# A change to a kernel

A Trainium2 kernel in raw Bass. Each change is traced through the code before it is run; then its result is given, and at the end why.

## The inputs

From the reference program:

~~~python
D_MODEL = 1024
BATCH = 1
SEQ = 512
DEPTH = 1
MIX_WIDTH = D_MODEL
CONV_WIDTH = MIX_WIDTH // 2
CONV_GROUPS = 8
CONV_K = 3
RET_WIDTH = MIX_WIDTH - CONV_WIDTH
RET_HEADS = 4
RET_HEAD_DIM = RET_WIDTH // RET_HEADS
RET_CHUNK = 128
ROPE_BASE = 10000.0
D_FF = 4 * D_MODEL
NORM_EPS = 1e-6
IN_COLS = 3 * CONV_WIDTH + 4 * RET_WIDTH
HEAD_DIM = 64
N_FOX_HEADS = 8
N_DSA_HEADS = 8
N_IDX_HEADS = 4
IDX_DIM = 64
TOPK_MAX = 256
Q_BLOCK = 128
N_BUCKETS = 32
MAX_DISTANCE = 128
D_FF_2 = 4 * D_MODEL
EPS = 1e-6
FOX_W = N_FOX_HEADS * HEAD_DIM
DSA_W = N_DSA_HEADS * HEAD_DIM
SPLIT_SIZES = [
    FOX_W, FOX_W, FOX_W,
    N_FOX_HEADS,
    DSA_W, DSA_W, DSA_W,
    N_IDX_HEADS * IDX_DIM,
    IDX_DIM,
    N_IDX_HEADS,
    D_MODEL, D_MODEL,
]
D_IN = int(sum(SPLIT_SIZES))
SPLIT_POINTS = [int(v) for v in np.cumsum(SPLIT_SIZES)[:-1]]
_drawn_inputs = setup_inputs
def setup_inputs(seed=0):
    out = dict(first_inputs(seed))
    for name, value in second_inputs(seed + 1).items():
        if name != "x":
            out[name + "_2"] = value
    return out
def setup_inputs(seed=0):
    import zlib
    import numpy as np
    out = dict(_drawn_inputs(seed))
    spreads = {}
    factors = {'ret_norm_g': 2.887,
     'g_norm1_2': 5.156,
     'b_forget_2': 7.234,
     'g_norm2_2': 3.928,
     'g_final_2': 2.906}
    for name, (base, spread) in spreads.items():
        noise = np.random.default_rng([zlib.crc32(name.encode()), seed]).standard_normal(out[name].shape)
        drawn = base * np.exp(spread * noise) if base else spread * noise
        out[name] = __import__('jax').numpy.asarray(drawn.astype(out[name].dtype))
    for name, factor in factors.items():
        out[name] = (out[name] * factor).astype(out[name].dtype)
    return out
~~~

## The kernel

This version passes the check below. Parts that the changes do not touch are left out, as marked.

~~~python
from contextlib import ExitStack
import concourse.bass as bass
import numpy as np
from concourse import mybir
F32 = mybir.dt.float32
F32R = mybir.dt.float32r
BF16 = mybir.dt.bfloat16
ALU = mybir.AluOpType
ACT = mybir.ActivationFunctionType
P = 128
T = 512
NT = T // P
D = 1024
KC = D // P
QW = D // 2
NQ = QW // P
DFF = 4 * D
NF = DFF // D
HEADS = 8
HD = 64
IDX_HEADS = 4
TOPK = min(256, T // 4)
EPS = 1e-6
SLOTS = 4
AHEAD = 2
BUCKETS = 32
NREL = T + P
MASKED = -3.0e38
TAKEN = -3.4e38
SA, SB, TR, OU = 4, 5, 6, 7
# ... lines 31 to 41 left out
VAT = {}
# ... lines 43 to 46 left out
NVEC = _n
# ... lines 48 to 52 left out
MLPS = ["mlp", "mlp2"]
# ... lines 54 to 56 left out
TAT = {}
_n = 0
for _name, _cols in TABS:
    TAT[_name] = _n
    _n += _cols
NTAB = _n
SMALL = TAT["onehot"]
# ... lines 64 to 94 left out
def wait(eng, sem, n):
    if not isinstance(n, int) or n > 0:
        eng.wait_ge(sem, n)
class Stage:
    def __init__(self, before, n, k, dmas=()):
# ... lines 100 to 105 left out
    def turn(self, s, i):
        return self.base[s] + i
    def landed(self, s, i):
        return self.raws[s] + 16 * self.dmas[s] * (i + 1)
def build(nc, tab, x, norm1_g, w_in, conv_w, conv_norm_g, ret_norm_g, w_out, norm2_g, w_up, w_down,
# ... lines 111 to 121 left out
    st_idx = Stage(st_mlp, 1, 3, [1, 1, 3])
# ... lines 123 to 135 left out
    with ctx:
        def sb(name, shape, dt=F32, where=ctx):
            return where.enter_context(nc.sbuf_tensor(name, shape, dt))
        sems = {}
        def sem(name):
            if name not in sems:
                sems[name] = ctx.enter_context(nc.semaphore(name))
            return sems[name]
# ... lines 144 to 154 left out
        small = sb("small", [P, SMALL])
        ident = small[:, TAT["ident"]:TAT["ident"] + P]
        group64 = small[:, TAT["group64"]:TAT["group64"] + P]
        identb, causalb = sb("identb", [P, P], BF16), sb("causalb", [P, P], BF16)
        ones = sb("ones", [P, P])
        epsc, spare = sb("epsc", [P, 1]), sb("spare", [P, 1])
        vec = sb("vec", [P, NVEC])
# ... lines 162 to 165 left out
        bfor = sb("bfor", [HEADS, 1])
        rowsum, rinv, mneg = sb("rowsum", [P, 8]), sb("rinv", [P, 8]), sb("mneg", [P, 8])
        wtok = sb("wtok", [P, NT * IDX_HEADS])
        top8 = sb("top8", [P, 8])
        odd = ExitStack()
        probt_odd = sb("probt_odd", [P, TURNED], where=odd)
        prob_evens = sb("prob_evens", [P, 2, KEYROW], where=odd)
        odd.close()
        nt = sb("nt", [P, 3, T])
        nsq = sb("nsq", [P, 2, T])
        nrs = sb("nrs", [P, T])
# ... lines 177 to 185 stand in the diff
        start.close()
        acc = sb("acc", [P, 6 * D], where=one)
        mix = ExitStack()
        rope = sb("rope", [P, 2, T], where=mix)
        cosr, sinr = rope[:, 0, :], rope[:, 1, :]
        ccs = sb("ccs", [P, T], where=mix)
# ... lines 192 to 199 stand in the diff
        osb, sg, silu = sb("osb", [P, T], where=mix), sb("sg", [P, T], where=mix), sb("silu", [P, T], where=mix)
        prod, ycv = sb("prod", [P, T + 2], where=mix), sb("ycv", [P, T], where=mix)
        r1 = sb("r1", [P, T], where=mix)
        r1sq = qf
# ... lines 204 to 209 stand in the diff
        vtoks = sb("vtoks", [P, 2, NT, QW], where=merge)
        q_up, q_dn = sb("q_up", [P, 4, T], F32R, where=merge), sb("q_dn", [P, 4, T], F32R, where=merge)
        merge.close()
        m_hi, m_lo = sb("m_hi", [P, KC, T], F32R, where=two), sb("m_lo", [P, KC, T], F32R, where=two)
        keys_done = ExitStack()
        gates = sb("gates", [P, 4, T], where=keys_done)
        keys_done.close()
# ... lines 217 to 224 left out
        index = ExitStack()
# ... lines 226 to 236 left out
        ps = ctx.enter_context(nc.psum_tensor("ps", [P, 8, T], F32))
# ... lines 238 to 241 left out
        bank_free = [sem(f"bank_free{s}") for s in range(SLOTS)]
# ... lines 243 to 248 left out
        def _(sp):
# ... lines 250 to 266 left out
            def brow_copy():
                sp.wait_ge(sem("brow_read"), 2)
                sp.dma_start(bias_rows[:, 0:1, :],
                             bass.AP(fbrow[:].tensor, fbrow[:].offset, [fbrow[:].ap[0], [0, 1], [1, NREL]])
                             ).then_inc(sem("brow_out"), 16)
            def brow_spread(j):
                if j == 0:
                    sp.wait_ge(sem("brow_out"), 16)
                h = 2 * j * P * NREL
                sp.dma_start(bass.AP(bias_rows.tensor, h + NREL, [[P * NREL, 2], [NREL, P - 1], [1, NREL]]),
                             bass.AP(bias_rows.tensor, h, [[P * NREL, 2], [0, P - 1], [1, NREL]])
                             ).then_inc(sem("brow_out"), 16)
# ... lines 279 to 288 left out
            for name, n in VECS[1:]:
# ... lines 290 to 294 left out
                else:
# ... lines 296 to 313 stand in the diff
            def ada_load(q, d, i, b):
                sp.wait_ge(sem(f"ada_used{b}"), q * 4 + 2 * d + i + 1)
# ... lines 316 to 329 stand in the diff
                        load(st_mlp, s, q * 4 + i, (whole, cols(w_up, q * D + i * 4 * P + s * P)))
                        if s == 0:
                            ada_load(q, 0, i, 1)
                        if s == 2:
                            ada_load(q, i, 1 - i, 0)
                for i in range(2):
                    for s in range(4):
                        src = w_down.rearrange("(q k p) n -> q p k n", q=NF, p=P)[
                            ds(q, 1), :, :, ds(i * 4 * P + s * P, P)].rearrange("q p k n -> p (q k) n")
                        load(st_mlp, s, q * 4 + 2 + i, (whole, src))
                        if s == 0:
# ... lines 341 to 349 stand in the diff
            load(st_idx, 1, 0, (whole, cols(w_in_2, W2_QI + P)))
            load(st_idx, 2, 0, (lambda d: d[:, :, 0:HD], cols(w_in_2, W2_KI, HD)),
                 (lambda d: d[:, :, HD:HD + HEADS], cols(w_in_2, W2_F, HEADS)),
                 (lambda d: d[:, :, HD + 32:HD + 32 + IDX_HEADS], cols(w_in_2, W2_WI, IDX_HEADS)))
# ... lines 354 to 360 left out
                load(st_att, 1, g, (whole, cols(w_in_2, at_k + g % NQ * P)))
# ... lines 362 to 367 stand in the diff
                else:
                    src = bass.AP(bias_rows.tensor, P - 1 + 2 * (p - NQ) * P * NREL,
# ... lines 370 to 379 stand in the diff
            sp.wait_ge(sem("ada_ready"), 3)
            sp.dma_start(gate_vec.rearrange("(m p) -> p m", p=P), ada[:, 5 * KC:6 * KC], allow_slow_non_contiguous=True
                         ).then_inc(sem("forget_out"), 16)
            for g in range(1, 2 * NQ):
# ... lines 384 to 389 stand in the diff
                else:
                    load(st_bra, 2, m, (lambda d: d[:, 0:NQ, :], cols(w_branch_fox_2, m * P)),
                         (lambda d: d[:, NQ:KC, :], cols(w_branch_dsa_2, m * P)))
            with sp.Fori(0, KC // 4) as i:
# ... lines 394 to 397 left out
            for dst, src in ((gate_row, gate_vec), (gfin_row, g_final_2)):
                sp.dma_start(dst[:], bass.AP(src.tensor, src.offset, [[0, P], [1, D]])).then_inc(sem("rows_in"), 16)
# ... lines 400 to 414 left out
            sp.dma_start(out[0, KEYROW:T, QW:D], otok[:, NT - 1, QW:D]).then_inc(sem("out"), 16)
            sp.wait_ge(sem("out"), 16 * (NT + 1))
        @block.gpsimd
        def _(pool):
            for s in range(1, SLOTS):
                pool.sem_inc(lo_ready[s], 1)
            pool.memset(ones[:], 1.0).then_inc(sem("const"), 1)
            pool.memset(epsc[:], EPS).then_inc(sem("const"), 1)
# ... lines 423 to 446 left out
        def _(pe):
            def unit(st, s, i, r_hi, r_lo, chunk_ready=None, part=(0, KC), cols=P, ks=range(KC), bank=None,
                     opens=True, closes=True):
                bank = s if bank is None else bank
                if opens:
                    pe.wait_ge(lo_ready[s], st.turn(s, i) + 1)
                    wait(pe, bank_free[s], st.turn(s, i))
# ... lines 454 to 462 left out
                if closes:
                    last.then_inc(used[s], 1)
            def square_sum(name, between=None):
                pe.wait_ge(sem("total"), sums_before(name) + KC)
                pe.matmul(ps[:, SA, :], ones[:], nt[:, 2, :], start=True, stop=False)
                if between:
                    between()
# ... lines 470 to 484 stand in the diff
                    last = pe.matmul(ps[:, TR, 2 * i:2 * i + 2], nsq[:, (KC - 1) % 2, i * P:(i + 1) * P], gones[:],
                                     start=False, stop=(i == NT - 1))
                last.then_inc(sem("norm_sum"), 1)
# ... lines 488 to 509 left out
            pe.transpose(ps[:, KC - 1, 0:KC], vrow[0:KC, :], ident[0:KC, 0:KC]).then_inc(sem("gain_turned"), 1)
            def turn_chunks(c):
                pe.wait_ge(sem(f"x_in{c}"), 16)
                for m in (2 * c, 2 * c + 1):
# ... lines 514 to 517 left out
                    for i in range(NT):
                        last = turn_in(i, m)
# ... lines 520 to 530 stand in the diff
                    t = slice(b * P, (b + 1) * P)
                    last = pe.matmul(ps[:, SA, t], kf[:, t], qf[:, t], start=True, stop=True)
                last.then_inc(sem("ret_s"), 1)
                for b in range(NT - 1):
                    last = pe.transpose(ps[:, SB, b * P:(b + 1) * P], kf[:, b * P:(b + 1) * P], ident)
# ... lines 536 to 608 left out
            unit(st_ret, 0, 0, u_hi, u_lo, part=(0, 2), closes=False)
            pe.wait_ge(sem("x_ready"), KC)
            pe.wait_ge(sem("roots_spread"), NT)
            for i in range(NT):
# ... lines 613 to 622 stand in the diff
                ret(j, j - 1)
            def conv_sum(p):
                pe.wait_ge(sem("csq_ready"), p + 1)
                pe.matmul(ps[:, SB, :], group64, nsq[:, 1, :], start=True, stop=True
# ... lines 627 to 676 left out
            def ada_rows(n, at, opens=True, closes=True):
                for g in range(4):
                    j = 4 * n + g
                    last = pe.matmul(ps[32 * g:32 * g + 32, SB, :], pick[:, 32 - at:64 - at], acc[:, j * QW:(j + 1) * QW],
                                     start=opens, stop=closes)
                if closes:
                    last.then_inc(sem("ada_sum"), 1)
            def ada_turned(half):
                pe.wait_ge(sem("arow_ready"), half + 1)
                for b in range(4):
                    last = pe.transpose(ps[:, (OU, SB)[half], b * P:(b + 1) * P], adaw[:, half, b * P:(b + 1) * P], ident)
# ... lines 688 to 690 left out
            ada_rows(0, 0)
            for s in range(4):
                unit(st_mlp, s, NF * 4 - 1, y_hi, y_lo)
# ... lines 694 to 703 stand in the diff
                for k in range(KC):
                    c = slice(k * P, (k + 1) * P)
                    pe.wait_ge(sem("norm_hi"), before("n3") + k + 1)
                    for s in range(2):
                        if k == 0:
                            pe.wait_ge(lo_ready[s], st.turn(s, 0) + 1)
                            wait(pe, bank_free[s], st.turn(s, 0))
                        pe.matmul(ps[:, s, q], w_hi[:, s, c], u_hi[:, k, q], start=(k == 0), stop=False)
                        pe.matmul(ps[:, s, q], w_lo[:, s, c], u_hi[:, k, q], start=False, stop=False)
                    if k == 0:
                        pe.wait_ge(hi_ready[2], st.turn(2, 0) + 1)
                        wait(pe, bank_free[2], st.turn(2, 0))
# ... lines 716 to 729 left out
            def two_units_early(st, i, name):
                for k in range(KC):
                    c = slice(k * P, (k + 1) * P)
                    pe.wait_ge(sem("norm_hi"), before(name) + k + 1)
                    for s in range(2):
                        if k == 0:
                            pe.wait_ge(lo_ready[s], st.turn(s, i) + 1)
                            wait(pe, bank_free[s], st.turn(s, i))
# ... lines 738 to 779 left out
            def t_step(p, n):
                i, hh = n // 2, n % 2
                pe.wait_ge(sem("att_prob"), 8 * p + n + 1)
                wait(pe, sem(f"probt_ready{hh}"), NT * p + i)
# ... lines 784 to 786 left out
            def pv(p, i):
                pe.wait_ge(sem("probt_ready0"), NT * p + i + 1)
                pe.wait_ge(sem("probt_ready1"), NT * p + i + 1)
                if i == 0:
                    wait(pe, sem("att_y"), p)
# ... lines 792 to 799 left out
            def pairs(st, s, i):
                def one(k0):
                    return lambda: unit(st, s, i, u_hi, u_lo, part=(k0, k0 + 2), opens=(k0 == 0), closes=(k0 + 2 == KC))
                return [one(k0) for k0 in range(0, KC, 2)]
            def value_slot(r, s, between=None):
# ... lines 805 to 815 left out
                if s < SLOTS - 1:
                    for kk in range(2):
# ... lines 818 to 823 stand in the diff
                        if between:
                            between()
                else:
                    for i in range(NT):
                        block(0, i)
                        block(1, i).then_inc((sem("values"), used[s])[i == NT - 1], 1)
                        if between and i == 1:
# ... lines 831 to 984 left out
        def _(act):
# ... lines 986 to 999 left out
            def square(name, m, x_sem, x0, n=None):
                n = m if n is None else n
                act.wait_ge(sem(x_sem), x0 + m + 1)
                wait(act, sem("total"), sums_before(name) + m)
                act.activation(nsq[:, n % 2:n % 2 + 1, :], xres[:, ds(m, 1), :], ACT.Square
                               ).then_inc(sem("norm_sq"), 1)
            def row_copy(n, bank, i, c):
                act.wait_ge(sem("x_turned"), KC + n + 1)
                act.activation(xrow[:, i, c * QW:(c + 1) * QW], ps[:, bank, :], ACT.Copy).then_inc(sem("xrow_ready"), 1)
            def ada_row_copy(half):
                act.wait_ge(sem("ada_sum"), 2 * half + 1)
                act.activation(adaw[:, half, 0:QW], ps[:, SB, :], ACT.Copy).then_inc(sem("arow_ready"), 1)
            def norm(name, shift):
                if name == "n3":
                    act.wait_ge(sem("both_sums"), 2)
                    act.activation(rinv[:, 0:NT], mneg[:, 0:NT], ACT.Sqrt).then_inc(sem("norm_root"), 1)
                    act.wait_ge(sem("both_sums"), 3)
                    act.activation(rinv[:, NT:2 * NT], mneg[:, NT:2 * NT], ACT.Sqrt).then_inc(sem("norm_root"), 1)
                    act.wait_ge(sem("both_sums"), 5)
# ... lines 1019 to 1022 left out
                else:
                    row_copy(0, SB, 0, 0)
                    act.wait_ge(sem("norm_sum"), NORMS.index(name))
                    act.activation(nrs[:], ps[:, SA, :], ACT.Sqrt, bias=epsc[:, 0:1], scale=1.0 / D
                                   ).then_inc(sem("norm_root"), 1)
                    for m in range(KC):
                        if m == 0:
                            row_copy(1, TR, 1, 0)
                        act.wait_ge(sem("norm_t"), KC * SHIFTED.index(name) + m + 1)
                        act.activation(u_hi[:, m, :], xg[:, m, :], ACT.Copy).then_inc(sem("norm_hi"), 1)
                        if 2 <= m <= 4:
                            row_copy(m, (OU, 2, 3)[m - 2], (2, 0, 1)[m - 2], (0, 1, 1)[m - 2])
                    return
                for m in range(KC):
                    act.wait_ge(sem("norm_t"), KC * SHIFTED.index(name) + m + 1)
                    act.activation(u_hi[:, m, :], nt[:, m % 3, :], ACT.Identity,
# ... lines 1039 to 1044 stand in the diff
            act.dma_start(vrow[0:KC, :], norm1_g.rearrange("(j p) -> j p", p=P)).then_inc(sem("gain_in"), 16)
            act.dma_start(small[:, P:SMALL], tab[:, P:SMALL]).then_inc(sem("small_in"), 16)
            act.wait_ge(sem("const"), 2)
            fetch_sqrt()
            def first_half(half):
                c = slice(half * QW, (half + 1) * QW)
                act.wait_ge(*((sem("w_first"), 16) if half == 0 else (raw_ready[0], 16)))
                act.activation(w_hi[:, 0, c], raw[:, 0, c], ACT.Copy).then_inc(hi_ready[0], 1)
            def value_evac(st, r, i0=0, i1=NT):
                for i in range(i0, i1):
# ... lines 1055 to 1058 left out
                    if st is st_rv:
                        act.activation(vtok[:, i, :], ps[:, i, :], ACT.Copy, scale=rootc[:, i:i + 1]).then_inc(bank_free[i], 1)
                    else:
                        act.activation(vtoks[:, r - 1, i, :], ps[:, i, :], ACT.Copy).then_inc(bank_free[i], 1)
            first_half(0)
            act.wait_ge(sem("gain_ready"), 1)
            for m in range(KC):
                act.wait_ge(sem("x_turned"), m + 1)
                act.activation(u_hi[:, m, :], ps[:, SA + m % 4, :], ACT.Copy,
                               scale=vec[:, VAT["norm1_g"] + m:VAT["norm1_g"] + m + 1]).then_inc(sem("norm_hi"), 1)
# ... lines 1069 to 1080 left out
            act.activation(rootc[:], rootc[:], ACT.Sqrt, bias=epsc[:, 0:1], scale=1.0 / D
# ... lines 1082 to 1084 left out
            value_evac(st_rv, 0, 0, 2)
            cast(st_ret, 2, 0)
# ... lines 1087 to 1097 stand in the diff
                act.activation(ktok[:], ps[:, SB, 0:KEYROW], ACT.Copy, scale=onward[:, ds(p, 1)]
                               ).then_inc(sem("ktok_ready"), 1)
# ... lines 1100 to 1109 left out
            def ret_hi(p):
                act.wait_ge(sem("ret_y"), p + 1)
                act.activation(y_hi[:, ds(NQ + p, 1), :], nt[:, 1:2, :], ACT.Copy).then_inc(sem("ret_hi"), 1)
            def sigmoid(j):
                act.wait_ge(sem("gate_in"), j + 1)
                wait(act, sem("silu_ready"), j)
# ... lines 1116 to 1160 left out
            for i in range(KC // 4):
                for s in range(4):
# ... lines 1163 to 1166 left out
                    act.wait_ge(sem("vec_ready"), 1)
                    act.activation(u_hi[:, ds(i * 4 + s, 1), :], xres[:, ds(i * 4 + s, 1), :], ACT.Copy,
                                   scale=vec[:, ds(VAT["norm2_g"] + i * 4 + s, 1)]).then_inc(sem("norm_hi"), 1)
# ... lines 1170 to 1264 left out
            def relu(n):
                i = n // IDX_HEADS + 1
                act.wait_ge(sem("idx_s"), n + 1)
                act.activation(ps[:, SA + n % 2, 0:(i + 1) * P], ps[:, SA + n % 2, 0:(i + 1) * P], ACT.Relu,
                               scale=HD ** -0.5).then_inc(sem("relu_ready"), 1)
# ... lines 1270 to 1287 left out
            def turned_last(p):
                act.wait_ge(sem("att_t"), 8 * p + 7)
                wait(act, sem("att_o"), NT * p)
                act.activation(turned(probt_even, NT - 1), ps[:, TURNS[0], :].rearrange("p (j t) -> p j t", t=P), ACT.Copy
                               ).then_inc(sem("probt_ready0"), 1)
            def turned_odd(p, i):
                keys = (i + 1) * P
                act.wait_ge(sem("att_t"), 8 * p + 2 * i + 2)
                wait(act, sem("att_o"), NT * (p - 1) + i + 1)
                act.activation(turned(probt_odd, i), ps[:, TURNS[1], 0:keys].rearrange("p (j t) -> p j t", t=P), ACT.Copy
                               ).then_inc(sem("probt_ready1"), 1)
            def y_evac(p):
                act.wait_ge(sem("att_o"), NT * (p + 1))
                act.activation(y_hi[:, ds(p, 1), :], ps[:, OU:OU + 1, :], ACT.Copy).then_inc(sem("att_hi"), 1)
# ... lines 1302 to 1318 left out
            act.dma_start(forget_rows, nt[0:HEADS, 1, :]).then_inc(sem("forget_out"), 16)
            ahead(st_val, 2, 1)
            ahead(st_val, 3, 1)
            value_evac(st_val, 2)
            q_hi(0, False)
            q_hi(0, True)
            ahead(st_att, 0, 0)
            k_hi(0)
            ahead(st_att, 1, 0)
            exps(0, 0)
            q_hi(1, False)
            exps(0, 1)
# ... lines 1331 to 1334 left out
            def gate_copy(s):
                act.wait_ge(used[s], st_bra.turn(s, 0) + 1)
                act.activation(gates[:, s, :], ps[:, s, :], ACT.Copy).then_inc(bank_free[s], 1)
# ... lines 1338 to 1340 left out
            def gate(s, m):
                act.wait_ge(used[s], st_bra.turn(s, m) + 1)
                wait(act, sem("merged"), m - 1)
# ... lines 1344 to 1346 left out
            def m_round(m):
                act.wait_ge(sem("merged"), m + 1)
                act.activation(m_hi[:, m, :], nt[:, 2, :], ACT.Copy).then_inc(sem("m_hi"), 1)
# ... lines 1350 to 1454 left out
        def _(dve):
# ... lines 1456 to 1471 left out
            def norm(name, gain, shift):
# ... lines 1473 to 1476 left out
                                      ).then_inc(sem("both_sums"), 1)
                    dve.wait_ge(sem("both_sums"), 1)
                    dve.scalar_tensor_tensor(mneg[:, 0:NT], g, 1.0 / D, mneg[:, 0:NT], ALU.mult, ALU.add
                                             ).then_inc(sem("both_sums"), 1)
                    dve.tensor_scalar(mneg[:, NT:2 * NT], f, 1.0 / D, EPS, ALU.mult, ALU.add
                                      ).then_inc(sem("both_sums"), 1)
# ... lines 1483 to 1485 left out
                        dve.reciprocal(rinv[:, c], rinv[:, c]).then_inc(sem("both_sums"), 1)
                        if half:
                            break
                        dve.wait_ge(sem("both_sums"), 4)
# ... lines 1490 to 1501 left out
                for m in range(KC):
# ... lines 1503 to 1507 left out
                    else:
                        if m == 0:
                            dve.wait_ge(sem("norm_root"), ROOTED.index(name) + 1)
                            dve.wait_ge(sem("gained"), KC)
                        dve.scalar_tensor_tensor(xg[:, m, :], nrs[:], ada[:, shift + m:shift + m + 1], xg[:, m, :],
                                                 ALU.mult, ALU.add).then_inc(sem("norm_t"), 1)
# ... lines 1514 to 1524 left out
            dve.tensor_copy(identb[:], ident).then_inc(sem("masks"), 1)
            dve.memset(prod[:, 0:2], 0.0).then_inc(sem("masks"), 1)
            dve.wait_ge(sem("gain_turned"), 1)
            dve.tensor_copy(vec[:, 0:KC], ps[:, KC - 1, 0:KC]).then_inc(sem("gain_ready"), 1)
# ... lines 1529 to 1537 left out
            dve.tensor_copy(causalb[:], small[:, TAT["causal"]:TAT["causal"] + P]).then_inc(sem("masks"), 1)
# ... lines 1539 to 1541 left out
            dve.wait_ge(sem("const"), 2)
            for i in range(NT):
# ... lines 1544 to 1550 stand in the diff
            dve.wait_ge(sem("vec_ready"), 1)
            def rotate(s, j, dst):
# ... lines 1553 to 1560 left out
                dve.tensor_tensor(dst[:], dst[:], nt[:, 2, :], ALU.add).then_inc(sem("rotated"), 1)
# ... lines 1562 to 1569 left out
            def ret_states(p):
                dve.wait_ge(sem("ret_o"), 2 * p + 1)
                dve.tensor_copy(state[:, 0, :], ps[:, TR, 0:P]).then_inc(sem("sdec_ready"), 1)
                for b in range(1, NT - 1):
                    dve.wait_ge(sem("sdec_ready"), NT * p + b + 1)
                    dve.scalar_tensor_tensor(state[:, b, :], state[:, b - 1, :], apart[:, ds(p, 1)],
                                             ps[:, TR, b * P:(b + 1) * P], ALU.mult, ALU.add).then_inc(sem("sdec_ready"), 1)
# ... lines 1577 to 1593 left out
            def gate_in(j):
                dve.wait_ge(used[2], st_ret.turn(2, j) + 1)
                wait(dve, sem("ret_y"), j)
# ... lines 1597 to 1618 left out
            def conv_in(j):
                dve.wait_ge(used[0], st_conv.turn(0, j) + 1)
                wait(dve, sem("prod_ready"), j)
# ... lines 1622 to 1628 stand in the diff
            def conv(j):
# ... lines 1630 to 1642 stand in the diff
                dve.tensor_tensor(ycv[:], ycv[:], r1[:], ALU.mult).then_inc(sem("ycv_done"), 1)
            def conv_norm(p):
# ... lines 1645 to 1647 left out
                dve.scalar_tensor_tensor(nt[:, 0, :], ycv[:], vec[:, ds(VAT["conv_norm_g"] + p, 1)], sg[:],
# ... lines 1649 to 1668 left out
            def add(st, n, s, i, m, scale, done):
                dve.wait_ge(used[s], st.turn(s, n) + 1)
                dve.wait_ge(bank_free[s], st.turn(s, n))
                dve.scalar_tensor_tensor(xres[:, ds(m, 1), :], ps[:, s:s + 1, :], scale, xres[:, ds(m, 1), :],
                                         ALU.mult, ALU.add).then_inc(sem(done), 1)
                dve.wait_ge(sem(done), i + 1)
                dve.sem_inc(bank_free[s], 1)
            def ada_piece(q, d, i, b):
# ... lines 1677 to 1683 left out
                else:
                    dve.scalar_tensor_tensor(a, adaw[:, b, :], c, a, ALU.mult, ALU.add).then_inc(sem("acc_done"), 1)
                dve.wait_ge(sem("acc_done"), 2 * n + b + 2)
                dve.sem_inc(sem(f"ada_used{b}"), 1)
            def wout(st, scale, done, next_norm, gained=False):
                clear_total(next_norm)
                for i in range(KC // 4):
                    for s in range(4):
# ... lines 1692 to 1697 left out
                                              ).then_inc(sem("gained"), 1)
                        if i * 4 + s < KC - 1:
                            add_square(next_norm, i * 4 + s)
                        if gained and i == 1 and s % 2:
                            ada_piece(0, 0, 0, s // 2)
            dve.wait_ge(sem("brow_out"), 16)
            wout(st_out, lambda m: 1.0, "x_mixed", "n2", gained=True)
            def modulation(half):
                a = 16 * half
                gain, g_at = (gain1, VAT["g_norm1_2"]) if half == 0 else (gain2, VAT["g_norm2_2"])
                dve.wait_ge(sem("ada_sum"), 2 * half + 2)
                turned_ada = ps[:, (OU, SB)[half], :].rearrange("p (b g r) -> p g b r", b=4, g=4)
                for n in range(1 + half):
                    c = slice(a + 16 * n, a + 16 * (n + 1))
                    dve.tensor_tensor(ada[:, c].rearrange("p (g b) -> p g b", g=4), turned_ada[:, :, :, n],
                                      vec[:, VAT["b_ada_2"]:VAT["b_ada_2"] + 6 * KC][:, c].rearrange("p (g b) -> p g b", g=4),
                                      ALU.add).then_inc(sem("ada_ready"), 1)
                dve.wait_ge(sem("ada_ready"), 1 + 2 * half)
                at = KC + half * 3 * KC
                dve.scalar_tensor_tensor(gain[:], ada[:, at:at + KC], 1.0, vec[:, g_at:g_at + KC],
                                         ALU.add, ALU.mult).then_inc(sem("gains"), 1)
# ... lines 1719 to 1722 left out
            def mlp(st, name, next_norm, factor):
                def up_step(q, i, s):
                    if s == 0:
                        wait(dve, sem("mlp_x"), q * KC + mlp_before(name))
# ... lines 1727 to 1741 left out
                def down(q, i, last=False):
                    for s in range(4):
# ... lines 1744 to 1747 left out
                        wait(dve, sem("mlp_x"), n)
# ... lines 1749 to 1751 left out
                        dve.tensor_tensor(xres[:, ds(m, 1), :], nt[:, 0:1, :], xres[:, ds(m, 1), :], ALU.add
# ... lines 1753 to 1755 left out
                        if last and m == KC - 1:
                            modulation(0)
# ... lines 1758 to 1767 stand in the diff
                    up(q)
                    for i in range(2):
                        down(q, i)
                up(NF - 1)
# ... lines 1772 to 1774 left out
            def mlp_rows():
                st, name = st_mlp2, "mlp2"
                facts = rinv[:, 0:NT]
# ... lines 1778 to 1796 left out
                def down(q, r):
                    c = slice(r * QW, (r + 1) * QW)
                    dve.wait_ge(sem("mlp_x"), q * KC + (mlp_before(name) + r * NT))
                    for i in range(NT):
                        tile_done(q, r, i)
                        dve.scalar_tensor_tensor(gated[i], ps[:, i, :], facts[:, i:i + 1], gate_row[:, c], ALU.mult, ALU.mult
                                                 ).then_inc(bank_free[i], 1)
                    for i in range(NT):
                        dve.wait_ge(bank_free[i], st.turn(i, q * 4 + 2 + r) + 1)
                        dve.tensor_tensor(xrow[:, i, c], xrow[:, i, c], gated[i], ALU.add).then_inc(sem("mlp_x"), 1)
# ... lines 1807 to 1816 stand in the diff
                with dve.Fori(1, NF - 1) as q:
                    with dve.Fori(0, 2) as i:
# ... lines 1819 to 1821 left out
                q = NF - 1
                with dve.Fori(0, 2) as i:
                    up(q, i)
                for s in range(SLOTS):
                    dve.wait_ge(raw_ready[s], st.landed(s, NF * 4 - 1))
# ... lines 1827 to 1837 left out
                def second_half(i):
                    tile_done(q, 1, i)
                    dve.scalar_tensor_tensor(xrow[:, i, QW:D], ps[:, i, :], facts[:, i:i + 1], xrow[:, i, QW:D],
                                             ALU.mult, ALU.add).then_inc(sem("mlp_x"), 1)
                def invert(i):
                    dve.wait_ge(sem("norm_root"), ROOTED.index("n5") + i + 1)
                    dve.reciprocal(rootc[:, i:i + 1], rootc[:, i:i + 1]).then_inc(sem("norm_rinv"), 1)
                def finish(i):
                    dve.wait_ge(sem("norm_rinv"), INVERTED.index("n5") + i + 1)
                    dve.scalar_tensor_tensor(otok[:, i, QW:D], xrow[:, i, QW:D], rootc[:, i:i + 1], gfin_row[:, QW:D],
                                             ALU.mult, ALU.mult).then_inc(sem("otok0"), 1)
                def last_front():
                    dve.wait_ge(used[1], st.turn(1, NF * 4 - 1) + 1)
# ... lines 1851 to 1853 left out
                def last_quarter(h):
# ... lines 1855 to 1862 left out
                    dve.scalar_tensor_tensor(x, ps[:, SA + h, 0:QW // 2], facts[:, NT - 1:NT], x,
                                             ALU.mult, ALU.add).then_inc(sem("mlp_x"), 1)
# ... lines 1865 to 1875 left out
                dve.scalar_tensor_tensor(mneg[:, 2 * NT - 1:2 * NT], rowsum[:, 0:1], 1.0 / D, mneg[:, 2 * NT - 1:2 * NT],
                                         ALU.mult, ALU.add).then_inc(sem("row_mean"), 1)
# ... lines 1878 to 1880 left out
            dve.tensor_tensor(gsq[:], vec[:, VAT["final_norm_g"]:VAT["final_norm_g"] + KC],
                              vec[:, VAT["final_norm_g"]:VAT["final_norm_g"] + KC], ALU.mult).then_inc(sem("squares"), 1)
            dve.wait_ge(sem("squares"), 2)
            dve.tensor_copy(gones[:, 0:1], ones[:, 0:1]).then_inc(sem("squares"), 1)
# ... lines 1885 to 1891 left out
            def final_norm(m0, m1):
                for m in range(m0, m1):
# ... lines 1894 to 1900 stand in the diff
            dve.memset(q_dn[0:HD, 1:4:2, :].bitcast(F32), 0.0).then_inc(sem("q_ready"), 1)
# ... lines 1902 to 1910 stand in the diff
            dve.wait_ge(sem("wi_turned"), 1)
            for i in range(NT):
                last = dve.tensor_scalar(wtok[:, IDX_HEADS * i:IDX_HEADS * (i + 1)],
                                         ps[:, TR, i * 64 + 32:i * 64 + 32 + IDX_HEADS], IDX_HEADS ** -0.5, None, ALU.mult)
            last.then_inc(sem("wtok_ready"), 1)
            def forget_gates():
# ... lines 1917 to 1927 stand in the diff
            plan = selection_plan((2, 2, 2, 2, 21, 2, 1, 1, 0, 0, 0) + (0,) + (1,) * (4 * NQ - 1))
# ... lines 1929 to 1941 left out
            for n in range(IDX_HEADS * (NT - 1)):
# ... lines 1943 to 1949 left out
                if h == 0:
                    dve.tensor_scalar(wk, ps[:, SA + n % 2, 0:keys], w, 0.0, ALU.mult, ALU.add).then_inc(sem("idx_acc"), 1)
# ... lines 1952 to 1955 left out
                if h == IDX_HEADS - 1:
                    dve.wait_ge(sem("idx_acc"), n + 1)
                    d = work[:, i - 1, keys - P:keys]
                    dve.tensor_tensor(d, d, causalb[:], ALU.add).then_inc(sem("iscore"), 1)
                if n == 1:
                    forget_gates()
            def logits(p, n):
# ... lines 1963 to 1967 left out
                if p < NQ:
                    tab = tab2[:, 2 * (p % 2) + n % 2, 0:keys]
                else:
                    tab = tab2[:, 2 * (p % 2) + n % 2, T - keys:T]
# ... lines 1972 to 2090 left out
~~~

## The check

Each version is built for the chip and then run in the instruction-level simulator with its race detector on. The run must end, and the outputs must be finite and agree with the reference within bounds. A version can fail by a data race, a semaphore race, a deadlock, NaN or inf, wrong values, a read of memory that it has not written, or a refusal by the build. The simulator fills memory that was never written with NaN and refuses most reads of bytes that still belong to an earlier tile. The race detector takes semaphore waits and drains, with what follows from them, as order. Queue order serves between TensorE's matmuls and transposes, except in the row-tile case below; on another engine it does not order a compute instruction's write after an earlier compute instruction's read, whatever the distance. It also counts as data races, when nothing orders them, two engines on one PSUM bank and 32-partition quadrant, reads included; two matmuls from different row tiles of one tiling mode into one bank and quadrant; and two Pool instructions in which different Q7 cores both read or both write the same 16 partitions, the cores being counted from each operand's start partition. A wait on an engine's compute instruction covers its earlier compute instructions. Most reads of SBUF or PSUM bytes last written under another tensor's name are refused, padding included.

## Change 1, to the kernel above

~~~diff
--- before.py
+++ after.py
@@ -177,9 +177,6 @@
         one = ExitStack()
         fades = sb("fades", [P, P + 4 * NQ], where=one)
         keep, within, onward, apart, outward = [fades[:, 0:P]] + [fades[:, P + n * NQ:P + (n + 1) * NQ] for n in range(4)]
-        rows_made = ExitStack()
-        fbrow = sb("fbrow", [HEADS, NREL], where=rows_made)
-        rows_made.close()
         start = ExitStack()
         xtok = sb("xtok", [P, NT, D], where=start)
         vtok = sb("vtok", [P, NT, QW], where=start)
@@ -192,8 +189,6 @@
         qf, kf = sb("qf", [P, T], where=mix), sb("kf", [P, T], where=mix)
         pre = ExitStack()
         vrow = sb("vrow", [NVEC, P], where=pre)
-        oneh = sb("oneh", [BUCKETS, NREL], where=pre)
-        rbias = sb("rbias", [BUCKETS, HEADS], where=pre)
         pre.close()
         sdec = sb("sdec", [P, T], where=mix)
         ktok, state = sb("ktok", [P, KEYROW], where=mix), sb("state", [P, NT - 1, P], where=mix)
@@ -204,6 +199,9 @@
         mix.close()
         adaw = sb("adaw", [P, 2, 6 * D // 4], where=one)
         gones, pick = sb("gones", [P, 2], where=one), sb("pick", [P, 64], where=one)
+        fbrow = sb("fbrow", [HEADS, NREL], where=one)
+        oneh = sb("oneh", [BUCKETS, NREL], where=one)
+        rbias = sb("rbias", [BUCKETS, HEADS], where=one)
         one.close()
         two = ExitStack()
         merge = ExitStack()
@@ -296,18 +294,14 @@
                     src = src.rearrange("(j p) -> j p", p=P)
                 sp.dma_start(vrow[VAT[name]:VAT[name] + n, :], src
                               ).then_inc(sem("vrow_in"), 16)
-            sp.dma_start(oneh[:], tab[0:BUCKETS, TAT["onehot"]:TAT["onehot"] + NREL]).then_inc(sem("bias_in"), 16)
-            sp.dma_start(rbias[:], rel_bias_2).then_inc(sem("bias_in"), 16)
-            sp.dma_start(bfor[:], b_forget_2.rearrange("(h a) -> h a", a=1)).then_inc(sem("bfor_in"), 16)
+            sp.dma_start(bfor[:], b_forget_2.rearrange("(h a) -> h a", a=1)).then_inc(sem("rope_in"), 16)
             sp.dma_start(rope[:], tab[:, TAT["cos"]:TAT["cos"] + 2 * T].rearrange("p (a t) -> p a t", a=2)
                           ).then_inc(sem("rope_in"), 16)
             ret_loads(0)
             sp.dma_start(fades[:], tab[:, TAT["keep"]:TAT["keep"] + P + 4 * NQ]).then_inc(sem("decay_in"), 16)
             ret_loads(1)
-            brow_copy()
             with sp.Fori(2, NQ) as j:
                 ret_loads(j)
-            brow_spread(0)
             with sp.Fori(0, NQ) as j:
                 for s, at in enumerate([W1_CC, W1_CH, W1_CB]):
                     load(st_conv, s, j, (whole, cols(w_in, at + j * P)))
@@ -316,14 +310,15 @@
                 src = w_ada_2.rearrange("(q k p) n -> q k p n", q=NF, p=P)[
                     ds(q, 1), d, :, ds(i * 3 * D + b * 3 * D // 2, 3 * D // 2)]
                 sp.dma_start(adaw[:, b, :], src.rearrange("q p n -> p (q n)")).then_inc(sem(f"ada_in{b}"), 16)
-            brow_spread(1)
             for i in range(KC // 4):
                 for s in range(4):
                     load(st_out, s, i, (whole, cols(w_out, i * 4 * P + s * P)))
                     if i == 1 and s == 2:
                         sp.wait_ge(sem("mix_done"), 1)
                         ada_load(0, 0, 0, 0)
-            brow_spread(2)
+                        sp.dma_start(oneh[:], tab[0:BUCKETS, TAT["onehot"]:TAT["onehot"] + NREL]
+                                     ).then_inc(sem("bias_in"), 16)
+                        sp.dma_start(rbias[:], rel_bias_2).then_inc(sem("bias_in"), 16)
             def quarter(q, last=False):
                 for i in range(2):
                     for s in range(4):
@@ -341,9 +336,7 @@
                             ada_load(q, 1, i, 1)
                         if s == 2 and not (last and i == 1):
                             ada_load(q + i, 1 - i, 1 - i, 0)
-            quarter(0)
-            brow_spread(3)
-            with sp.Fori(1, NF - 1) as q:
+            with sp.Fori(0, NF - 1) as q:
                 quarter(q)
             quarter(NF - 1, True)
             load(st_idx, 0, 0, (whole, cols(w_in_2, W2_QI)))
@@ -362,6 +355,8 @@
             def tab_load(p):
                 if p >= 2:
                     sp.wait_ge(sem("att_logit"), 8 * (p - 1))
+                if p == NQ:
+                    sp.wait_ge(sem("brow_out"), 16 * (NQ + 1))
                 dst = tab2[:, 2 * (p % 2):2 * (p % 2) + 2, :]
                 if p < NQ:
                     src = bass.AP(forget_rows.tensor, 2 * p * T, [[0, P], [T, 2], [1, T]])
@@ -370,10 +365,10 @@
                                   [[NREL - 1, P], [P * NREL, 2], [1, T]])
                 sp.dma_start(dst, src).then_inc(sem("tab_in"), 16)
             value_loads(0, W2_FV)
+            brow_copy()
             value_loads(1, W2_DV)
             att_loads(0)
             sp.wait_ge(sem("ada_sum"), 4)
-            sp.wait_ge(sem("brow_out"), 16 * (NQ + 1))
             sp.wait_ge(sem("forget_out"), 16)
             tab_load(0)
             tab_load(1)
@@ -384,6 +379,9 @@
                 att_loads(g)
                 if g >= 2:
                     tab_load(g)
+                if g == 1:
+                    for j in range(NQ):
+                        brow_spread(j)
             for s, m in bra_order:
                 if s < 2:
                     load(st_bra, s, m, (whole, cols(w_in_2, (W2_GF, W2_GD)[s] + m * P)))
@@ -470,15 +468,14 @@
                 pe.wait_ge(sem("norm_sq"), sums_before(name) + KC)
                 pe.matmul(ps[:, SA, :], ones[:], nsq[:, (KC - 1) % 2, :], start=False, stop=True
                           ).then_inc(sem("norm_sum"), 1)
-            def both_sums():
+            def both_sums(between):
                 pe.wait_ge(sem("total_f"), KC)
                 pe.wait_ge(sem("total"), sums_before("n3") + KC)
                 for i in range(NT):
                     t = slice(i * P, (i + 1) * P)
                     pe.matmul(ps[:, TR, 2 * i:2 * i + 1], nt[:, 1, t], ones[:, 0:1], start=(i == 0), stop=False)
                     pe.matmul(ps[:, TR, 2 * i + 1:2 * i + 2], nt[:, 2, t], ones[:, 0:1], start=False, stop=False)
-                for _ in range(2):
-                    pe.matmul(ps[:, SB, 0:2 * P], ones[:], small[:, 0:2 * P], start=True, stop=True)
+                between()
                 pe.wait_ge(sem("norm_sq"), sums_before("n3") + KC)
                 pe.wait_ge(sem("squares"), 4)
                 for i in range(NT):
@@ -520,11 +517,13 @@
                     last.then_inc(sem("x_turned"), 1)
             def bias_rows_made():
                 pe.wait_ge(sem("bias_in"), 32)
-                pe.matmul(ps[0:HEADS, SB, :], rbias[:], oneh[:, 0:T], start=True, stop=True)
-                pe.matmul(ps[0:HEADS, OU, 0:P], rbias[:], oneh[:, T:NREL], start=True, stop=True
+                pe.wait_ge(bank_free[2], st_idx.turn(2, 0))
+                pe.matmul(ps[0:HEADS, 2, :], rbias[:], oneh[:, 0:T], start=True, stop=True)
+                pe.matmul(ps[0:HEADS, TR, 2 * P:3 * P], rbias[:], oneh[:, T:NREL], start=True, stop=True
                           ).then_inc(sem("brow_done"), 1)
+            def vectors_turned():
                 pe.wait_ge(sem("vrow_in"), 16 * (len(VECS) - 1))
-                pe.transpose(ps[:, OU, P:P + NVEC], vrow[:], ident[0:NVEC, 0:NVEC]).then_inc(sem("brow_done"), 1)
+                pe.transpose(ps[:, OU, 0:NVEC], vrow[:], ident[0:NVEC, 0:NVEC]).then_inc(sem("vec_turned"), 1)
             def ret_scores(p):
                 pe.wait_ge(sem("qk_ready"), 2 * p + 2)
                 for b in range(NT):
@@ -613,10 +612,9 @@
                 last = pe.transpose(ps[:, SA, i * P:(i + 1) * P], osb[:, i * P:(i + 1) * P], ident)
             last.then_inc(sem("gain_turned"), 1)
             unit(st_ret, 0, 0, u_hi, u_lo, part=(2, KC), opens=False)
-            bias_rows_made()
+            vectors_turned()
             unit(st_ret, 1, 0, u_hi, u_lo)
             unit(st_ret, 2, 0, u_hi, u_lo)
-            pe.wait_ge(sem("brow_read"), 2)
             pe.wait_ge(sem("vec_ready"), 1)
             ret_scores(0)
             with pe.Fori(1, NQ) as j:
@@ -694,10 +692,10 @@
                 if s == 1:
                     ada_turned(0)
             pe.wait_ge(sem("acc_done"), PIECES + 1)
-            both_sums()
-            ada_rows(1, 0, closes=False)
+            both_sums(lambda: ada_rows(1, 0, closes=False))
             ada_rows(2, 1, opens=False)
             roots_turned(0)
+            bias_rows_made()
             roots_turned(1)
             def idx_units():
                 st, q = st_idx, slice(P, T)
@@ -818,6 +816,8 @@
                         for i in range(NT):
                             if s == 0 and kk == 0:
                                 pe.wait_ge(bank_free[i], st_idx.turn(2, 0) if r == 0 and i == 2 else st_val.turn(i, r))
+                                if r == 0 and i == 2:
+                                    pe.wait_ge(sem("brow_read"), 1)
                             last = block(kk, i)
                         if kk == 1:
                             last.then_inc(used[s], 1)
@@ -1039,6 +1039,13 @@
                                    bias=ada[:, shift + m:shift + m + 1]).then_inc(sem("norm_hi"), 1)
                     if m == 2:
                         ada_row_copy(1)
+                    if m == 4:
+                        act.wait_ge(sem("brow_done"), 1)
+                        act.activation(fbrow[:, 0:T], ps[0:HEADS, 2, :], ACT.Copy, scale=HD ** 0.5
+                                       ).then_inc(sem("brow_read"), 1)
+                    if m == 6:
+                        act.activation(fbrow[:, T:NREL], ps[0:HEADS, TR, 2 * P:3 * P], ACT.Copy, scale=HD ** 0.5
+                                       ).then_inc(sem("brow_read"), 1)
             for s in range(1, SLOTS):
                 act.sem_inc(hi_ready[s], 1)
             act.dma_start(small[:, 0:P], tab[:, 0:P]).then_inc(sem("gain_in"), 16)
@@ -1087,11 +1094,8 @@
             value_evac(st_rv, 0, 2, NT)
             act.wait_ge(sem("gain_turned"), 2)
             act.activation(r1[:], ps[:, SA, :], ACT.Copy).then_inc(sem("r1_ready"), 1)
-            act.wait_ge(sem("brow_done"), 1)
-            act.activation(fbrow[:, 0:T], ps[0:HEADS, SB, :], ACT.Copy, scale=HD ** 0.5).then_inc(sem("brow_read"), 1)
-            act.wait_ge(sem("brow_done"), 2)
-            act.activation(fbrow[:, T:NREL], ps[0:HEADS, OU, 0:P], ACT.Copy, scale=HD ** 0.5).then_inc(sem("brow_read"), 1)
-            act.activation(vec[:, KC:NVEC], ps[:, OU, P + KC:P + NVEC], ACT.Copy).then_inc(sem("vec_ready"), 1)
+            act.wait_ge(sem("vec_turned"), 1)
+            act.activation(vec[:, KC:NVEC], ps[:, OU, KC:NVEC], ACT.Copy).then_inc(sem("vec_ready"), 1)
             def keys_turned(p):
                 act.wait_ge(sem("decay_in"), 16)
                 act.wait_ge(sem("ret_s"), 2 * p + 2)
@@ -1544,7 +1548,7 @@
                 dve.tensor_scalar(osb[:, i * P:(i + 1) * P], ones[:], rootc[:, i:i + 1], None, ALU.mult
                                   ).then_inc(sem("roots_spread"), 1)
             dve.wait_ge(sem("r1_ready"), 1)
-            dve.wait_ge(sem("rope_in"), 16)
+            dve.wait_ge(sem("rope_in"), 32)
             dve.tensor_tensor(cosr, cosr, r1[:], ALU.mult).then_inc(sem("rope_r"), 1)
             dve.tensor_tensor(sinr, sinr, r1[:], ALU.mult).then_inc(sem("rope_r"), 1)
             dve.wait_ge(sem("rope_r"), 2)
@@ -1622,7 +1626,7 @@
                 dve.tensor_tensor(ccs[:], ps[:, 0, :], r1sq[:], ALU.mult).then_inc(bank_free[0], 1)
                 dve.wait_ge(used[1], st_conv.turn(1, j) + 1)
                 dve.wait_ge(bank_free[0], st_conv.turn(0, j) + 1)
-                wait(dve, sem("conv_y3"), j)
+                wait(dve, sem("conv_taps"), 3 * j)
                 dve.tensor_tensor(prod[:, 2:T + 2], ps[:, 1, :], ccs[:], ALU.mult).then_inc(sem("prod_ready"), 1)
                 dve.wait_ge(sem("prod_ready"), j + 1)
                 dve.sem_inc(bank_free[1], 1)
@@ -1630,13 +1634,13 @@
                 taps = [vec[:, ds(VAT["conv_w"] + t * NQ + j, 1)] for t in range(3)]
                 wait(dve, sem("conv_t"), j)
                 dve.tensor_scalar(ycv[:], prod[:, 2:T + 2], taps[2], None, ALU.mult).then_inc(sem("conv_taps"), 1)
-                dve.wait_ge(sem("conv_taps"), 2 * j + 1)
+                dve.wait_ge(sem("conv_taps"), 3 * j + 1)
                 dve.scalar_tensor_tensor(ycv[:], prod[:, 1:T + 1], taps[1], ycv[:], ALU.mult, ALU.add
                                          ).then_inc(sem("conv_taps"), 1)
-                dve.wait_ge(sem("conv_taps"), 2 * j + 2)
+                dve.wait_ge(sem("conv_taps"), 3 * j + 2)
                 dve.scalar_tensor_tensor(ycv[:], prod[:, 0:T], taps[0], ycv[:], ALU.mult, ALU.add
-                                         ).then_inc(sem("conv_y3"), 1)
-                dve.wait_ge(sem("conv_y3"), j + 1)
+                                         ).then_inc(sem("conv_taps"), 1)
+                dve.wait_ge(sem("conv_taps"), 3 * j + 3)
                 dve.wait_ge(used[2], st_conv.turn(2, j) + 1)
                 dve.tensor_tensor(ycv[:], ps[:, 2, :], ycv[:], ALU.mult).then_inc(bank_free[2], 1)
                 dve.wait_ge(bank_free[2], st_conv.turn(2, j) + 1)
@@ -1758,10 +1762,10 @@
                 up(0)
                 dve.wait_ge(sem("norm_sum"), NORMS.index("n2"))
                 dve.tensor_scalar(factor[:], ps[:, SA, :], 1.0 / D, EPS, ALU.mult, ALU.add
-                                  ).then_inc(sem("mean_sq"), 1)
-                dve.wait_ge(sem("mean_sq"), MLPS.index(name) + 1)
+                                  ).then_inc(sem("factor"), 1)
+                dve.wait_ge(sem("factor"), 2 * MLPS.index(name) + 1)
                 dve.reciprocal(factor[:], factor[:]).then_inc(sem("factor"), 1)
-                dve.wait_ge(sem("factor"), MLPS.index(name) + 1)
+                dve.wait_ge(sem("factor"), 2 * MLPS.index(name) + 2)
                 for i in range(2):
                     down(0, i)
                 with dve.Fori(1, NF - 1) as q:
@@ -1807,10 +1811,10 @@
                 with dve.Fori(0, 2) as i:
                     up(0, i)
                 dve.wait_ge(sem("row_squares"), NT)
-                dve.tensor_scalar(facts, rowsum[:, 0:NT], 1.0 / D, EPS, ALU.mult, ALU.add).then_inc(sem("mean_sq"), 1)
-                dve.wait_ge(sem("mean_sq"), 2)
+                dve.tensor_scalar(facts, rowsum[:, 0:NT], 1.0 / D, EPS, ALU.mult, ALU.add).then_inc(sem("factor"), 1)
+                dve.wait_ge(sem("factor"), 3)
                 dve.reciprocal(facts, facts).then_inc(sem("factor"), 1)
-                dve.wait_ge(sem("factor"), 2)
+                dve.wait_ge(sem("factor"), 4)
                 dve.wait_ge(sem("rows_in"), 32)
                 for r in range(2):
                     down(0, r)
@@ -1894,7 +1898,7 @@
                     g = VAT["final_norm_g"] + m
                     dve.scalar_tensor_tensor(xres[:, m, :], xres[:, m, :], vec[:, g:g + 1], rfin[:],
                                              ALU.mult, ALU.mult).then_inc(sem("x_final"), 1)
-            dve.wait_ge(sem("bfor_in"), 16)
+            dve.wait_ge(sem("rope_in"), 32)
             dve.wait_ge(sem("masks"), 3)
             dve.tensor_copy(sel[:, 0, 0:P], causalb[:]).then_inc(sem("sel_ready"), 1)
             dve.memset(q_dn[HD:P, 0:4:2, :].bitcast(F32), 0.0)
@@ -1902,9 +1906,9 @@
             dve.wait_ge(sem("fw_ready"), 1)
             dve.wait_ge(sem("norm_u"), before("n3") + KC)
             f = fw[0:HEADS, :]
-            dve.tensor_scalar(nt[0:HEADS, 1, :], f, bfor[:, 0:1], None, ALU.add).then_inc(sem("fgate_z"), 1)
-            dve.tensor_scalar(nt[0:HEADS, 2, :], f, bfor[:, 0:1], 0.0, ALU.add, ALU.min).then_inc(sem("fgate_z"), 1)
-            dve.wait_ge(sem("fgate_z"), 2)
+            dve.tensor_scalar(nt[0:HEADS, 1, :], f, bfor[:, 0:1], None, ALU.add).then_inc(sem("fgate_log"), 1)
+            dve.tensor_scalar(nt[0:HEADS, 2, :], f, bfor[:, 0:1], 0.0, ALU.add, ALU.min).then_inc(sem("fgate_log"), 1)
+            dve.wait_ge(sem("fgate_log"), 2)
             dve.scalar_tensor_tensor(nt[0:HEADS, 1, :], nt[0:HEADS, 2, :], -2.0, nt[0:HEADS, 1, :],
                                      ALU.mult, ALU.add).then_inc(sem("fgate_abs"), 1)
             dve.memset(nrs[0:HEADS, :], 1.0).then_inc(sem("fgate_abs"), 1)
@@ -1917,11 +1921,11 @@
                 dve.wait_ge(sem("fgate_act"), 2)
                 dve.tensor_tensor(nt[0:HEADS, 2, :], nt[0:HEADS, 2, :], nt[0:HEADS, 1, :], ALU.subtract
                                   ).then_inc(sem("fgate_log"), 1)
-                dve.wait_ge(sem("fgate_log"), 1)
+                dve.wait_ge(sem("fgate_log"), 3)
                 dve.wait_ge(sem("fgate_abs"), 2)
                 dve.tensor_tensor_scan(nt[0:HEADS, 0, :], nrs[0:HEADS, :], nt[0:HEADS, 2, :], 0.0, ALU.mult, ALU.add
                                        ).then_inc(sem("fgate_log"), 1)
-                dve.wait_ge(sem("fgate_log"), 2)
+                dve.wait_ge(sem("fgate_log"), 4)
                 dve.tensor_scalar(nt[0:HEADS, 1, :], nt[0:HEADS, 0, :], -(HD ** 0.5), None, ALU.mult
                                   ).then_inc(sem("forget_ready"), 1)
             dve.wait_ge(sem("wtok_ready"), 1)
~~~

### Trace

1. The hunks, in order.
- Allocation: `fbrow` leaves `rows_made`, and `oneh` and `rbias` leave `pre`. All three now sit in `one` after `pick`.
- SP head: the `oneh`/`rbias` loads go, and the `bfor` load now increments `rope_in`. `brow_copy()` and `brow_spread(0)` go.
- SP: `brow_spread(1)`, `(2)` and `(3)` go. `oneh`/`rbias` load after `mix_done`. `quarter(0)` joins the loop.
- SP: `tab_load(NQ)` waits `brow_out` 80. `brow_copy()` sits between the two `value_loads`, and the four spreads come at g = 1.
- PE: `both_sums(between)` loses its dummy matmuls into SB. `bias_rows_made` writes bank 2 and TR columns 256 to 383, and runs between the two `roots_turned` calls. `vectors_turned` is split off into OU. The `brow_read` 2 wait goes, and `value_slot` gains a `brow_read` 1 wait.
- ACT: the `fbrow` copies move into the n3 norm loop at m = 4 and m = 6. The `vec` copy waits `vec_turned`.
- DVE: `rope_in` 32; `conv_y3` merges into `conv_taps`, `mean_sq` into `factor`, `fgate_z` into `fgate_log`.

2. SBUF placement. `one` holds `fades` (576 B), `acc` (24,576 B), `adaw` (12,288 B), `gones` (8 B) and `pick` (256 B). `fbrow` therefore starts near 37,704 B into `one`, and `oneh` near 40,264 B. These bytes lie under the `mix` buffers. Are those still live when `oneh` is loaded? SP runs `sp.wait_ge(sem("mix_done"), 1)` just before, the same wait that guards `adaw`. `fbrow` is written later still, in the n3 norm. Which tensors of `two` overlie these bytes during n3 cannot be fully seen, because the tensors of lines 217 to 236 are left out.

3. `rope_in`: two SP DMAs give 16 each, and both printed waits ask for 32, the full total. A value of 32 can only mean that both have landed. The first wait was the rope wait and the second guards `bfor`; both are satisfied.

4. `conv_taps`: trip j makes three increments. For j = 0 the waits are 1, 2, 3; for j = 1 they are 4, 5, 6; for j = 3 they are 10, 11, 12. `conv_in(j)` waits 3j, the end of trip j-1: 0, 3, 6, 9. All printed increments are on DVE, so no count is met by a foreign increment.

5. `factor`: `mlp` is index 0, giving values 1 and 2 with waits 1 and 2. `mlp_rows` gives 3 and 4 with waits 3 and 4. `fgate_log`: two increments and wait 2, the subtract gives 3 and wait 3, the scan gives 4 and wait 4. The counts agree.

6. PE banks. `vectors_turned` writes OU columns 0 to NVEC. ACT reads KC to NVEC and increments `vec_ready`, for which PE still waits before `ret_scores(0)`. The removed `brow_read` 2 wait guarded SB, which ACT no longer reads there, so nothing is lost. In `both_sums`, `ada_rows(1, 0, closes=False)` writes SB with `start=True`, after `acc_done` PIECES + 1; its partner `ada_rows(2, 1, opens=False)` accumulates on it later, with only TR matmuls between. The Trainium skill's PSUM page says that `first_mm` clears only the bits of its own bank and quadrants, so TR work leaves SB's bits alone.

7. Bias rows at PE. They need `bias_in` 32 and `bank_free[2]` at `st_idx.turn(2, 0)`. ACT reads bank 2 at m = 4, and `value_slot` waits `brow_read` 1 before writing that bank. The TR read at m = 6 precedes ACT's `norm_hi` for m = 7, which PE needs before an n3 unit closes. Whether the left-out `roots_turned` and idx slot-2 matmuls touch TR or bank 2 meanwhile is not shown.

8. Now every wait on `brow_out`. Its printed increments are those of `brow_copy` (16) and four `brow_spread` calls (16 each). Printed waits: `brow_spread(0)` at 16, `tab_load(NQ)` at 80, and one more on DVE, which no hunk touches:
`dve.wait_ge(sem("brow_out"), 16)`
`wout(st_out, lambda m: 1.0, "x_mixed", "n2", gained=True)`
The nearest DVE hunks end near line 1647 and resume near 1758, so this line stays. Before the change, `brow_copy()` ran on SP after `ret_loads(1)`, well ahead of `st_out`, and the wait was met early. Can it still be met?

9. Follow it. `brow_out` reaches 16 only through `brow_copy`, now after `value_loads(0, W2_FV)`, behind all of the mlp and idx loads in SP's own order. `brow_copy` first runs `sp.wait_ge(sem("brow_read"), 2)`. Those two increments now exist only in ACT's n3 loop, after m = 4 and m = 6.

10. ACT reaches m = 4 of n3 after `norm_t` from DVE's n3 norm and after `brow_done` from PE, which follows `both_sums` and the whole mlp. DVE's n3 norm follows `wout(st_out, ...)` and `mlp` on DVE's queue, and DVE stands at the wait before `wout`. So DVE waits for `brow_copy`, which waits for ACT at n3, which waits for DVE. Could a spread raise the count first? No: `brow_spread(0)` itself waits for 16 and runs after `brow_copy`. SP cannot even get that far: the `ada_load` calls among the mlp weight loads need `ada_used`, which DVE raises through `ada_piece` after the stuck wait.

11. Remaining places. With the order cured by nothing else, `tab_load(NQ)` at 80 counts 16 + 4 × 16 correctly. `brow_spread` covers heads 2j and 2j+1 for j = 0 to 3, all eight. The folded `quarter` loop, `Fori(0, NF - 1)` and then `quarter(NF - 1, True)`, covers q = 0 to 3.

12. Weighing. The cycle on `brow_out` between DVE, SP and ACT stands on every schedule and is met before any n3-time access to the new banks or buffers can run. The unseen overlays and bank uses of steps 2 and 7 would come later. The forecast is a hang, with DVE stopped ahead of `wout(st_out, ...)`.

Verdict before the run: it deadlocks (chance of passing: 3 in 100).

### Result

The version deadlocked.

~~~text
DeadlockException: Deadlock detected!
simulate(): machine quiescent with 43 timeline(s) still parked — deadlock:
  core 0 I-10991: parked on SemWait { wait: SyncWait { sync_type: semaphore, id: 109, ant_name: Some("lo_ready1"), wait_mode: sem_ge_reg, wait_value: None, wait_reg: Some("SP_tmp_191") }, receive_overhead_ns: 0 }
  core 0 I-1892: parked on SemWait { wait: SyncWait { sync_type: semaphore, id: 116, ant_name: Some("bank_free0"), wait_mode: sem_ge_imm, wait_value: Some(11), wait_reg: None }, receive_overhead_ns: 29 }
~~~

## Trying a fix

Steps 8 to 10 found it. DVE waits for `brow_out` 16 before `wout(st_out, ...)`, but `brow_copy` now needs ACT's n3 copies. The cut message lists 2 of 43 timelines: I-10991 at `lo_ready1`, I-1892 at `bank_free0` 11, consistent with slots that DVE no longer frees.

~~~diff
--- before.py
+++ after.py
@@ -368,4 +368,5 @@
             brow_copy()
             value_loads(1, W2_DV)
+            sp.wait_ge(sem("brow_out"), 16)
             att_loads(0)
             sp.wait_ge(sem("ada_sum"), 4)
@@ -1705,5 +1706,4 @@
                         if gained and i == 1 and s % 2:
                             ada_piece(0, 0, 0, s // 2)
-            dve.wait_ge(sem("brow_out"), 16)
             wout(st_out, lambda m: 1.0, "x_mixed", "n2", gained=True)
             def modulation(half):
~~~

Without the DVE wait the cycle is open: `fbrow` now lies after `acc`, so `wout` and its `ada_piece` calls no longer overwrite it. The copy out of `fbrow` instead completes before `att_loads(0)` and the table loads, where later tensors of `two` likely take those bytes. That SP wait follows `brow_copy` and cannot form a cycle. The risk is an index-time tensor or PSUM use in left-out lines that overlaps `fbrow`, `oneh`, bank 2 or TR. Chance of passing: 62 in 100.

The patched version passed the check.

The pass confirms that dropping the VectorE wait opens the cycle; the patched version was not run on a chip. The patch cures the deadlock. The added `sp.wait_ge(sem("brow_out"), 16)` rests on a guess at left-out overlays in `two`, and no run tested it alone. It gives up issuing `att_loads(0)` while the copy is in flight.

## Why change 1 failed

A semaphore wait can be met only if the producer's chain needs nothing queued behind that wait; this follows from the code's queue order and semaphore counts.

In the passing kernel that wait kept `acc` writes off `fbrow`, which shared bytes with `acc` under `rows_made`; there `brow_copy()` came early enough to meet it.

On a chip. A chip would hang too (not run): the Trainium skill's page on debugging hangs lists unsatisfiable semaphore waits as a cause.

The trace in hindsight. The forecast was right, and steps 8 to 10 decided it. Recounted: 16 + 4 × 16 = 80 matches `16 * (NQ + 1)`; 576 + 24,576 + 12,288 + 8 + 256 = 37,704, and 2,560 more gives 40,264. The `conv_taps`, `factor` and `fgate_log` counts hold. Steps 2 and 7 rested in part on left-out lines and said so. The pass of the patched version settles their open doubts for the simulator only: with the added SP wait, the overlay in `two` and the uses of bank 2 and TR raise nothing.

To carry over. When a producer such as `brow_copy` is moved later on its queue, or its inputs are made later on another engine, list every remaining wait on its semaphore, untouched ones included, and check that none stands on a queue ahead of work the producer now needs. When the buffer moves too, ask which overlay each old wait guarded and which one needs a wait now.
